# A change to a kernel

A Trainium2 kernel in raw Bass. Each change is traced through the code before it is run; then its result is given, and at the end why.

## The inputs

From the reference program:

~~~python
D_MODEL = 1024
BATCH = 1
SEQ = 256
DEPTH = 1
DEC_BATCH = 1
DEC_SEQ = 1024
PAST_LEN = 256
GRID_W = 64
N_DIR = 2
HG_WIDTH = 512
HG_HEADS = 4
HG_DK = 128
HG_DV = HG_WIDTH // HG_HEADS
HG_CHUNK = 16
LRU_WIDTH = 512
LRU_BLOCKS = 8
LRU_BLOCK = LRU_WIDTH // LRU_BLOCKS
LRU_C = 8.0
CONV_W = 4
CONV_LEFT = 2
D_FF = 4 * D_MODEL
EPS = 1e-6
POS_BASE = 10000.0
HG_QF = N_DIR * HG_HEADS * HG_DK
SPLITS = (HG_QF, 2 * HG_QF, 2 * HG_QF + HG_WIDTH, 2 * HG_QF + 2 * HG_WIDTH,
          2 * HG_QF + 2 * HG_WIDTH + LRU_WIDTH)
IN_COLS = 2 * HG_QF + 2 * HG_WIDTH + 2 * LRU_WIDTH
MIX_WIDTH = HG_WIDTH + LRU_WIDTH
kernel_name = "hybrid_hgrn2_rglru_diffusion_step"
_drawn_inputs = setup_inputs
def setup_inputs(seed: int = 0) -> dict:
    key = jax.random.key(seed)
    ks = jax.random.split(key, 26)
    def nrm(k, shape, s):
        return jax.random.normal(k, shape, jnp.float32) * s
    a8 = jax.random.uniform(ks[20], (DEPTH, N_DIR, LRU_WIDTH), jnp.float32, minval=0.9, maxval=0.999)
    a = a8 ** (1.0 / LRU_C)
    lam = jnp.log(a) - jnp.log1p(-a)
    return {
        'x_prompt': nrm(ks[0], (BATCH, SEQ, D_MODEL), 1.0),
        'x_sample': nrm(ks[1], (DEC_BATCH, DEC_SEQ, D_MODEL), 1.0),
        'c': nrm(ks[2], (DEC_BATCH, D_MODEL), 1.0),
        'state_hgrn': nrm(ks[3], (DEC_BATCH, DEPTH, N_DIR, HG_HEADS, HG_DK, HG_DV), 0.3),
        'state_rglru': nrm(ks[4], (DEC_BATCH, DEPTH, N_DIR, LRU_WIDTH), 0.5),
        'c_ctx': nrm(ks[5], (D_MODEL,), 1.0),
        'w_ada': nrm(ks[6], (DEPTH, D_MODEL, 6 * D_MODEL), 0.5 * D_MODEL ** -0.5),
        'b_ada': nrm(ks[7], (DEPTH, 6 * D_MODEL), 0.02),
        'norm1_gain': 1.0 + nrm(ks[8], (DEPTH, D_MODEL), 0.02),
        'norm2_gain': 1.0 + nrm(ks[9], (DEPTH, D_MODEL), 0.02),
        'w_in': nrm(ks[10], (DEPTH, D_MODEL, IN_COLS), D_MODEL ** -0.5),
        'hg_lb_logits': nrm(ks[11], (DEPTH + 1, N_DIR, HG_HEADS, HG_DK), 0.5),
        'hg_norm_gain': 1.0 + nrm(ks[12], (DEPTH, HG_HEADS, HG_DV), 0.02),
        'conv_w': nrm(ks[13], (DEPTH, CONV_W, LRU_WIDTH), CONV_W ** -0.5),
        'conv_b': nrm(ks[14], (DEPTH, LRU_WIDTH), 0.02),
        'lru_wa': nrm(ks[15], (DEPTH, N_DIR, LRU_BLOCKS, LRU_BLOCK, LRU_BLOCK), LRU_BLOCK ** -0.5),
        'lru_ba': nrm(ks[16], (DEPTH, N_DIR, LRU_WIDTH), 0.02),
        'lru_wx': nrm(ks[17], (DEPTH, N_DIR, LRU_BLOCKS, LRU_BLOCK, LRU_BLOCK), LRU_BLOCK ** -0.5),
        'lru_bx': nrm(ks[18], (DEPTH, N_DIR, LRU_WIDTH), 0.02),
        'lru_lambda': lam,
        'w_out': nrm(ks[21], (DEPTH, MIX_WIDTH, D_MODEL), MIX_WIDTH ** -0.5),
        'w_ff1': nrm(ks[22], (DEPTH, D_MODEL, D_FF), D_MODEL ** -0.5),
        'w_ff2': nrm(ks[23], (DEPTH, D_FF, D_MODEL), D_FF ** -0.5),
        'final_gain': 1.0 + nrm(ks[24], (D_MODEL,), 0.02),
    }
def setup_inputs(seed=0):
    import zlib
    import numpy as np
    out = dict(_drawn_inputs(seed))
    spreads = {}
    factors = {'state_hgrn': 64.0,
     'state_rglru': 3.594,
     'norm1_gain': 3.32,
     'norm2_gain': 18.345,
     'hg_norm_gain': 23.437,
     'lru_ba': 21.96,
     'lru_bx': 8.0,
     'final_gain': 24.529}
    for name, (base, spread) in spreads.items():
        noise = np.random.default_rng([zlib.crc32(name.encode()), seed]).standard_normal(out[name].shape)
        drawn = base * np.exp(spread * noise) if base else spread * noise
        out[name] = __import__('jax').numpy.asarray(drawn.astype(out[name].dtype))
    for name, factor in factors.items():
        out[name] = (out[name] * factor).astype(out[name].dtype)
    return out
~~~

## The kernel

This version passes the check below. Parts that the changes do not touch are left out, as marked.

~~~python
import concourse.bass as bass
from concourse import mybir
from contextlib import ExitStack
F32 = mybir.dt.float32
F32R = mybir.dt.float32r
I32 = mybir.dt.int32
ALU = mybir.AluOpType
ACT = mybir.ActivationFunctionType
P = 128
D_MODEL = 1024
CTX, LAT = 256, 1024
TOKENS = CTX + LAT
GRID_W = 64
KT = D_MODEL // P
IN_BLOCKS, FF_BLOCKS, ADA_BLOCKS = 32, 32, 48
HEADS, DIRS = 4, 2
CHUNKS = TOKENS // P
CTX_CHUNKS = CTX // P
EPS = 1e-6
LRU_C = 8.0
CONV_W, CONV_LEFT = 4, 2
TOK_BLOCKS = ((0, 256), (256, 512), (768, 512))
SEGS = ((0, CTX, 0), (CTX, LAT, 1))
GROUPS = ((0, 2), (2, 4), (6, 4))
T_V, T_GATE, T_Q0, T_F0, T_Q1, T_F1, T_LX, T_LG = range(8)
PER_HEAD = 8
VEC = {}
# ... lines 28 to 32 left out
NVEC = _at
LEVELS = 7
MASKED = 5
MASKS = 1 + DIRS * MASKED
POS_COLS = 4 * (LAT // GRID_W) + 4 * GRID_W
KB = 1024
BASE = 16512
AREA = BASE + 3840
class Ctx:
    pass
def ds(at, n=1):
    return bass.ds(at, n)
def peeled(eng, n, body):
    body(0)
    with eng.Fori(1, n) as i:
        body(i)
def first(i):
    return isinstance(i, int) and i == 0
def is_last(h):
    return isinstance(h, int) and h == HEADS - 1
def wait_apart(g, eng, sem, value):
    eng.wait_ge(sem, value)
    eng.wait_ge(g.constants_ready, 1)
def exact_product(nc, out, w_hi, w_lo, x_hi, x_lo, start, stop):
    nc.tensor.matmul(out, w_lo, x_hi, start=start, stop=False)
    nc.tensor.matmul(out, w_hi, x_lo, start=False, stop=False)
    return nc.tensor.matmul(out, w_hi, x_hi, start=False, stop=stop)
FOLD_STEPS = 7
def modulation_by_fold(ops, eng, g, raw, product, acc, i, step, acc_used, done):
    tiles_before, uses_before = i
    count = tiles_before * FOLD_STEPS
    n = 0
    for c, dst in enumerate((product, raw)):
        ops.tensor_tensor(dst.rearrange("p (k n) -> p k n", k=KT), raw.rearrange("p (k n) -> p k n", k=KT),
                          g.cond_s[:, :, c:c + 1].broadcast_to([P, KT, P]), ALU.mult).then_inc(step, 1)
        n += 1
        for half in (4 * P, 2 * P):
            eng.wait_ge(step, count + n)
            ops.tensor_tensor(dst[:, 0:half], dst[:, 0:half], dst[:, half:2 * half], ALU.add).then_inc(step, 1)
            n += 1
        if c == 0 and not first(uses_before):
            eng.wait_ge(acc_used, uses_before)
        eng.wait_ge(step, count + n)
        ops.tensor_tensor(acc[:, c, :], dst[:, 0:P], dst[:, P:2 * P], ALU.add).then_inc(done if c else step, 1)
        n += 1
    assert n == FOLD_STEPS + 1
def modulation_sum(nc, g, acc, column):
    for c in range(2):
        last = nc.tensor.matmul(column(c), acc[:, c, :], g.ones[:, 0:1], start=True, stop=True)
    return last
def at(nc, name, shape, dtype, kb):
    return nc.alloc_sbuf_tensor_at(name, shape, dtype, offset=AREA + int(kb * KB))
def modulation_and_input(nc, g, a):
    ctx = ExitStack()
    with ctx:
        sem = lambda n: ctx.enter_context(nc.semaphore(n))
# ... lines 89 to 95 left out
        product = at(nc, "fold_product", [P, 2, D_MODEL], F32, 191)
        acc = at(nc, "fold_acc", [P, 2, 2, P], F32, 187)
        consts_in, pos_in, cond_in, cond_ready = sem("consts_in"), sem("pos_in"), sem("cond_in"), sem("cond_ready")
        ada_in = [sem(f"ada_in{j}") for j in range(4)]
        ada_used = [sem(f"ada_used{j}") for j in range(4)]
        fold_step, acc_used = [sem(f"fold_step{j}") for j in range(2)], [sem(f"acc_used{j}") for j in range(2)]
        x_in = [sem(f"x_in{s}") for s in range(2)]
        x_used = [sem(f"x_used{s}") for s in range(2)]
        x_moved = [sem(f"x_moved{s}") for s in range(2)]
        squared = [sem(f"squared{s}") for s in range(2)]
        added_up = [sem(f"added_up{s}") for s in range(2)]
        summed = [sem(f"summed{s}") for s in range(2)]
        mod_ready, setup = sem("mod_ready"), sem("setup")
        n_lat = LAT // (2 * P)
        pos_r = pos[:, 0:4 * 16].rearrange("p (f r) -> p f r", f=4)
        pos_c = pos[:, 64:64 + 4 * 64].rearrange("p (f c) -> p f c", f=4)
        x = g.x_first
        block = ctx.enter_context(nc.Block())
        @block.sync
        def _(sp):
            def load_x(i):
                for s in range(2):
                    sp.wait_ge(x_used[s], i + 1)
                    sp.dma_start(x_tok[:, s, :], a["x_sample"][ds((i * 2 + s) * P, P), :]).then_inc(x_in[s], 16)
            def load_ada(i):
                for j in range(4):
                    if not first(i):
                        sp.wait_ge(ada_used[j], i)
                    sp.dma_start(ada_raw[:, j, :], a["w_ada"][ds(i * 4 + j), :, :].rearrange("a p n -> p (a n)")
                                 ).then_inc(ada_in[j], 16)
            sp.dma_start(g.ident[:, :], a["ident"]).then_inc(consts_in, 16)
            sp.dma_start(x_tok[:, 0, :], a["x_prompt"][0:P, :]).then_inc(x_in[0], 16)
            sp.dma_start(x_tok[:, 1, :], a["x_prompt"][P:2 * P, :]).then_inc(x_in[1], 16)
            load_ada(0)
            load_x(0)
            with sp.Fori(1, n_lat) as i:
                load_x(i)
                load_ada(i)
            for s in range(2):
                sp.dma_start(g.in_ring.raw[:, s, :], a["w_in"][s, :, :]).then_inc(g.in_ring.raw_in[s], 16)
        @block.gpsimd
        def _(pool):
            pool.wait_ge(cond_ready, 1)
            def fold(i):
                pool.wait_ge(ada_in[2], i * 16 + 16)
                modulation_by_fold(nc.gpsimd, pool, g, ada_raw[:, 2, :], product[:, 0, :], acc[:, 0, :, :], (i, i),
                                   fold_step[0], acc_used[0], ada_used[2])
            peeled(pool, n_lat, fold)
        @block.scalar
# ... lines 145 to 162 left out
        def _(pe):
            pe.wait_ge(consts_in, 16)
            def turn(i):
                for s in range(2):
                    pe.wait_ge(x_in[s], i * 16 + 16)
                    if not first(i):
                        pe.wait_ge(x_moved[s], i * 2)
                    for f in range(KT):
                        last = nc.tensor.transpose(g.bank[2 * s + f // 4][:, (f % 4) * P:(f % 4 + 1) * P],
                                                   x_tok[:, s, f * P:(f + 1) * P], g.ident[:, :])
                    last.then_inc(x_used[s], 1)
            def sums(i):
                pe.wait_ge(g.constants_ready, 1)
                for s in range(2):
                    pe.wait_ge(added_up[s], i + 1)
                    nc.tensor.matmul(g.bank[5][:, ds(i * 2 + s)], sq_sum[:, s, :], g.ones[:, 0:1],
                                     start=True, stop=True).then_inc(summed[s], 1)
            def modulation(i):
                for j in range(2):
                    pe.wait_ge(ada_in[j], i * 16 + 16)
                    for k in range(KT):
                        last = nc.tensor.matmul(g.bank[4][:, ds((i * 4 + j) * 2, 2)], ada_raw[:, j, k * P:(k + 1) * P],
                                                cond_s[:, k, :], start=(k == 0), stop=(k == KT - 1))
                    last.then_inc(ada_used[j], 1)
            def folded(i):
                for j in range(2):
                    pe.wait_ge(ada_used[2 + j], i + 1)
                    modulation_sum(nc, g, acc[:, j, :, :], lambda c: g.bank[4][:, ds((i * 4 + 2 + j) * 2 + c)]
                                   ).then_inc(acc_used[j], 1)
            turn(0)
            sums(0)
# ... lines 194 to 204 left out
        def _(dve):
# ... lines 206 to 213 left out
            def add_up(i):
                for s in range(2):
                    dve.wait_ge(squared[s], i + 1)
                    if not first(i):
                        dve.wait_ge(summed[s], i)
                    nc.vector.tensor_reduce(sq_sum[:, s, :], sq[:, s, :, :].rearrange("p k t -> p t k"),
                                            axis=mybir.AxisListType.X, op=ALU.add).then_inc(added_up[s], 1)
# ... lines 221 to 242 left out
            for j in range(2):
                dve.wait_ge(ada_used[j], n_lat)
                dve.wait_ge(acc_used[j], n_lat)
            nc.vector.tensor_tensor(g.mod[:, 0:16, :], g.bank[4][:, 0:32].rearrange("p (j c) -> p j c", c=2),
                                    g.v("b_ada", 0, 16).unsqueeze(2).broadcast_to([P, 16, 2]), ALU.add
# ... lines 248 to 255 left out
class Norm:
    PAIRS = KT // 2
    def __init__(self, nc, g, sem, name, x, gain_amp, shift, weights, source=None):
        self.nc, self.g, self.x, self.gain_amp, self.shift, self.weights, self.source = (
            nc, g, x, gain_amp, shift, weights, source)
        self.tmp = at(nc, name + "tmp", [P, 2, TOKENS], F32, 174)
        self.rstd_all = at(nc, name + "rstd_all", [P, TOKENS], F32, 184)
        self.root = at(nc, name + "root", [P, CHUNKS], F32, 190)
        self.rstd = at(nc, name + "rstd", [P, CHUNKS], F32, 190.125)
        self.rooted, self.rstd_ready, self.spread, self.rstd_all_ready = (
            sem(name + "rooted"), sem(name + "rstd_ready"), sem(name + "spread"), sem(name + "rstd_all_ready"))
        self.scaled = [sem(f"{name}scaled{s}") for s in range(2)]
        self.hi_done = [sem(f"{name}hi_done{s}") for s in range(2)]
        self.lo_done = [sem(f"{name}lo_done{s}") for s in range(2)]
    def wait_tile(self, eng, k):
        eng.wait_ge(self.lo_done[k % 2], len(SEGS) * (k // 2 + 1))
    @staticmethod
    def part(t, k, t0, n):
        return t[:, ds(k), t0:t0 + n].rearrange("p a t -> p (a t)")
    def sync(self, sp):
        for s in range(2):
            sp.dma_start(self.weights.raw[:, s, :], self.source[s, :, :]).then_inc(self.weights.raw_in[s], 16)
    def scalar(self, act):
# ... lines 279 to 281 left out
        for b, (t0, n) in enumerate(TOK_BLOCKS):
            act.wait_ge(self.spread, b + 1)
            nc.scalar.activation(self.rstd_all[:, t0:t0 + n], g.bank[b][:, 0:n], ACT.Copy
                                 ).then_inc(self.rstd_all_ready, 1)
        if self.source is not None:
            for s in range(2):
# ... lines 288 to 294 left out
    def tensor(self, pe):
        nc, g = self.nc, self.g
        pe.wait_ge(self.rstd_ready, 1)
        for b, (c0, kc) in enumerate(GROUPS):
            for c in range(kc):
                last = nc.tensor.matmul(g.bank[b][:, c * P:(c + 1) * P],
                                        self.rstd[:, c0 + c:c0 + c + 1].broadcast_to([P, P]), g.ident[:, :],
                                        start=True, stop=True)
            last.then_inc(self.spread, 1)
    def vector(self, dve):
        nc, g = self.nc, self.g
        dve.wait_ge(self.rooted, 1)
        nc.vector.reciprocal(self.rstd[:, :], self.root[:, :]).then_inc(self.rstd_ready, 1)
        dve.wait_ge(self.rstd_all_ready, len(TOK_BLOCKS))
        def scale(i):
            for s in range(2):
                if not first(i):
                    dve.wait_ge(self.lo_done[s], i * len(SEGS))
                for t0, n, c in SEGS:
                    nc.vector.scalar_tensor_tensor(self.tmp[:, s, t0:t0 + n], self.part(self.x, i * 2 + s, t0, n),
                                                   self.gain_amp(i * 2 + s, c), self.rstd_all[:, t0:t0 + n],
                                                   ALU.mult, ALU.mult).then_inc(self.scaled[s], 1)
        def low(i):
            for s in range(2):
                dve.wait_ge(self.hi_done[s], (i + 1) * len(SEGS))
                for t0, n, c in SEGS:
                    nc.vector.scalar_tensor_tensor(
                        self.part(g.h_lo, i * 2 + s, t0, n), self.tmp[:, s, t0:t0 + n], self.shift(i * 2 + s, c),
                        self.part(g.h_hi, i * 2 + s, t0, n).bitcast(F32), ALU.add, ALU.subtract
                    ).then_inc(self.lo_done[s], 1)
# ... lines 325 to 332 left out
    def first_products(self, pe, banks, signal):
        nc, g, w = self.nc, self.g, self.weights
        for s in range(2):
            pe.wait_ge(w.lo_ready[s], 1)
        for k in range(KT):
            self.wait_tile(pe, k)
            for s in range(2):
                for b, (t0, n) in enumerate(TOK_BLOCKS):
                    last = exact_product(nc, g.bank[banks[3 * s + b]][:, 0:n], w.hi[:, s, k * P:(k + 1) * P],
                                         w.lo[:, s, k * P:(k + 1) * P], g.h_hi[:, k, t0:t0 + n],
                                         g.h_lo[:, k, t0:t0 + n], k == 0, k == KT - 1)
                    if k == KT - 1:
                        last.then_inc(signal(s, b), 1)
def split_weights(nc, act, dve, i, s, ring):
    if act is not None:
        act.wait_ge(ring.raw_in[s], i * 16 + 16)
        if not first(i):
            act.wait_ge(ring.used[s], i)
        nc.scalar.activation(ring.hi[:, s, :], ring.raw[:, s, :], ACT.Copy).then_inc(ring.hi_ready[s], 1)
    if dve is not None:
        dve.wait_ge(ring.hi_ready[s], i + 1)
        nc.vector.tensor_tensor(ring.lo[:, s, :], ring.raw[:, s, :], ring.hi[:, s, :].bitcast(F32),
                                ALU.subtract).then_inc(ring.lo_ready[s], 1)
class Ring:
    def __init__(self, nc, name, kb, sem=None, raw_slots=2):
        if sem is not None:
            two = lambda n: [sem(f"{name}{n}{s}") for s in range(2)]
            self.raw_in, self.hi_ready, self.lo_ready, self.used = two("raw_in"), two("hi_ready"), two("lo_ready"), two("used")
        self.raw = at(nc, name + "raw", [P, raw_slots, D_MODEL], F32, kb)
        kb += 4 * raw_slots
        self.hi = at(nc, name + "hi", [P, 2, D_MODEL], F32R, kb)
        self.lo = at(nc, name + "lo", [P, 2, D_MODEL], F32R, kb + 8)
SLOTS = 3 * PER_HEAD
LEAD = 4
(S_SELF, S_LEVELS, S_HALF32, S_HALF64, S_KEYS, S_ADD, S_ADD2, S_OUT, S_OUT2, S_SUM, S_SPREAD) = (
    0, 1, 6, 7, 8, 9, 10, 11, 12, 13, 14)
S_GATES = 15
EARLY, LATE = (0, 1, 2, 4, 5, 6), (3, 7)
SPLIT_AT = {4: (0, 1), 5: (2, 3), 6: (4, 5)}
S_EARLY = 7
OUT_UNITS = 3 * KT
S_HEAD_SPLIT = S_GATES + 1
S_LATE_WEIGHTS = S_GATES + 3
FIRST_BANKS = (0, 1, 3, 4, 5, 6)
MIX_BANKS = (3, 4, 5, 6, 7)
STATE_ORDER = ((0, 0), (1, 0), (0, 1), (1, 2), (0, 2), (1, 1))
class Banks:
    def __init__(self, sem):
        uses = [("vt", n) for n in range(3)] + [("diag",)]
        uses += [("level", l, d) for l in range(MASKED) for d in range(DIRS)]
        uses += [("half32",), ("half64", 0), ("half64", 1)]
        uses += [("kt", d, n) for d, n in STATE_ORDER] + [("ds", d, n) for d, n in STATE_ORDER]
        uses += [("out", n) for n in range(3)] + [("sum",)] + [("spread", n) for n in range(3)]
        uses += [("lru", d, ax, b) for d in range(DIRS) for ax in range(2) for b in range(3)]
        self.where, self.count = {}, dict.fromkeys(MIX_BANKS, 0)
        for i, name in enumerate(uses):
            b = MIX_BANKS[i % len(MIX_BANKS)]
            self.where[name] = (b, self.count[b])
            self.count[b] += 1
        self.full = {b: sem(f"bank_full{b}") for b in MIX_BANKS}
        self.free = {b: sem(f"bank_free{b}") for b in MIX_BANKS}
    def bank(self, name):
        return self.where[name][0]
    def wait_free(self, eng, h, name):
        b, n = self.where[name]
        eng.wait_ge(self.free[b], h * self.count[b] + n + 1)
    def wait_full(self, eng, h, name):
        b, n = self.where[name]
        eng.wait_ge(self.full[b], h * self.count[b] + n + 1)
    def wait_read(self, eng, h, name):
        b, n = self.where[name]
        eng.wait_ge(self.free[b], h * self.count[b] + n + 2)
    def filled(self, ins, name):
        ins.then_inc(self.full[self.bank(name)], 1)
    def read(self, ins, name):
        ins.then_inc(self.free[self.bank(name)], 1)
def state_steps(d, n):
    c0, k = GROUPS[n]
    steps = []
    for c in (range(c0, c0 + k) if d == 0 else reversed(range(c0, c0 + k))):
        if c == (1, 0)[d]:
            steps.append((c, None))
        elif c != (CHUNKS - 1, CTX_CHUNKS)[d]:
            steps.append((c, c + 1 - 2 * d))
    return steps
def unit_bank(h, u):
    return FIRST_BANKS[u] if first(h) and u < 6 else u % 2
def early_units(step):
    n = SLOTS - S_EARLY
    return range(OUT_UNITS * (step - S_EARLY) // n, OUT_UNITS * (step - S_EARLY + 1) // n) if step >= S_EARLY else ()
STATE_STEPS = sum(len(state_steps(d, n)) - 1 for d, n in STATE_ORDER)
CONV_N = 7
SERIES = 8
SMALL_STEPS = 4 + 2 + 5 + (SERIES - 1) + 4
def small_constants(nc, dve, g, small, done, from_act):
    count = [0]
    def link(ins):
        count[0] += 1
        ins.then_inc(done, 1)
        dve.wait_ge(done, count[0])
    t = lambda i: small[:, i, :]
    vec = nc.vector
    lam = g.vecs[:, VEC["lam"]:VEC["lam"] + 8]
# ... lines 436 to 456 left out
def projections_and_mixers(nc, g, a):
    ctx = ExitStack()
    with ctx:
        ctx.enter_context(nc.cleanup_on_exit())
        sem = lambda n: nc.alloc_semaphore("mx_" + n)
# ... lines 462 to 464 left out
        norm = Norm(nc, g, sem, "norm1_", g.x_first, lambda k, c: g.amp1[:, ds(k), c], lambda k, c: g.m(k, c),
                    g.in_ring)
# ... lines 467 to 496 left out
        early_raw = buf("early_raw", [P, 6, TOKENS], 30)
# ... lines 498 to 505 left out
        ada_in, fold_step, acc_ready, acc_used = sem("ada_in"), sem("fold_step"), sem("acc_ready"), sem("acc_used")
# ... lines 507 to 522 left out
        early_in = [sem(f"early_in{k}") for k in range(6)]
# ... lines 524 to 531 left out
        QK_N = 2 + LEVELS * DIRS * 2
        def qk_count(level, d):
            return 1 + d if level == 0 else 2 + (2 * (level - 1) + d) * 2 + 2
        def turns(eng, project, mix, out):
            def turn(h, last):
                for u in range(SLOTS):
                    project(h, u, last)
                    if u < SLOTS - LEAD:
                        if not first(h):
                            mix(h - 1, u + LEAD)
                    else:
                        mix(h, u + LEAD - SLOTS)
            turn(0, False)
            with eng.Fori(1, HEADS - 1) as h:
                turn(h, False)
            turn(HEADS - 1, True)
            for step in range(LEAD, SLOTS):
                out(step)
                mix(HEADS - 1, step)
        block = ctx.enter_context(nc.Block())
        @block.sync
        def _(sp):
            def load_tile(h, t):
                sp.wait_ge(stored[t % 2], (h * (PER_HEAD // 2) + t // 2) * 16 + 16)
                sp.dma_start(tiles[t][:, :], g.proj[ds(h * PER_HEAD + t), :, :].rearrange("a p n -> p (a n)")
                             ).then_inc(tile_in[t], 16)
            def load_weights(h, j):
                s, i = j % 2, h * (PER_HEAD // 2) + j // 2
                if not first(i):
                    sp.wait_ge(lo_ready[s], i)
                    sp.dma_start(ring.raw[:, s, :], a["w_in"][ds(i * 2 + s), :, :].rearrange("a p n -> p (a n)")
                                 ).then_inc(raw_in[s], 16)
            def load_modulation(n):
                if not first(n):
                    sp.wait_ge(acc_ready, n)
                sp.dma_start(ada_raw[:, :], a["w_ada"][ds(16 + n), :, :].rearrange("a p n -> p (a n)")
                             ).then_inc(ada_in, 16)
            def project(h, u, last):
                if u % 3 == 1:
                    j = u // 3
                    if j + 2 < PER_HEAD:
                        load_weights(h, j + 2)
                    elif not last:
                        load_weights(h + 1, j + 2 - PER_HEAD)
                    if not (last and j == PER_HEAD - 1):
                        load_modulation(h * PER_HEAD + j + 1)
                if u == 11:
                    if first(h):
                        sp.wait_ge(spilled, 16)
                        sp.wait_ge(zeroed, 1)
# ... lines 582 to 585 left out
                if u == 13:
                    load_tile(h, T_F0)
                    if not first(h):
                        sp.wait_ge(head_stored, h * 16)
                    load_tile(h, T_GATE)
# ... lines 591 to 594 left out
            def mix(h, step):
                if step == 5:
                    if not first(h):
                        sp.wait_ge(tile_stored, h * 16)
                    load_tile(h, T_LX)
                    load_tile(h, T_LG)
                    if not first(h):
                        sp.wait_ge(last_stored, h * 32)
                    sp.wait_ge(states_zero, h * 2 + 2)
                    for d, c in ((0, CTX_CHUNKS), (1, CHUNKS - 1)):
                        sp.dma_start(state[d][:, c, :], a["state_hgrn"][d, ds(h), :, :].rearrange("a p n -> p (a n)")
                                     ).then_inc(states_in, 16)
                    for ax, w in enumerate(("lru_wa", "lru_wx")):
                        for half in range(2):
                            part = slice(64 * half, 64 * half + 64)
                            sp.dma_start(lru_w[part, 2 * ax:2 * ax + 2, part],
                                         a[w][:, ds(h * 2 + half), :, :].rearrange("r a d e -> d (r a) e")
                                         ).then_inc(lru_w_in, 16)
                if step == S_OUT2:
                    for d in range(DIRS):
                        bk.wait_read(sp, h, ("ds", d, 0))
                        sp.dma_start(a["new_hgrn"][d, ds(h), :, :].rearrange("a p n -> p (a n)"), last_state[d][:, :]
                                     ).then_inc(last_stored, 16)
                if step == S_GATES and not is_last(h):
                    sp.wait_ge(head_done, h + 1)
                    sp.dma_start(g.mix_out[ds(h), :, :].rearrange("a p n -> p (a n)"), gate[:, :]
                                 ).then_inc(head_stored, 16)
                if step == SLOTS - 1 and not is_last(h):
                    sp.wait_ge(tile_done, h + 1)
                    sp.dma_start(g.mix_out[ds(h + HEADS), :, :].rearrange("a p n -> p (a n)"), lg[:, :]
                                 ).then_inc(tile_stored, 16)
            def out(step):
                if step == LEAD:
                    sp.wait_ge(used[1], IN_BLOCKS // 2)
                    sp.wait_ge(head_stored, (HEADS - 1) * 16)
                    sp.wait_ge(tile_stored, (HEADS - 1) * 16)
                    sp.dma_start(out_raw[:, :], a["w_out"][0, :, :]).then_inc(out_in, 16)
                    for i, k in enumerate(EARLY):
                        sp.dma_start(early_raw[:, i, :], g.mix_out[k, :, :]).then_inc(early_in[i], 16)
                if step == LEAD + 2:
                    sp.wait_ge(acc_ready, IN_BLOCKS)
                    for s in range(2):
                        sp.wait_ge(stored[s], IN_BLOCKS // 2 * 16)
                    sp.dma_start(g.x[:, 0, :], g.x_scratch[:, 0:TOKENS]).then_inc(x_in[0], 16)
                    sp.dma_start(g.x[:, 1:KT, :].rearrange("p k t -> p (k t)"), g.x_scratch[:, TOKENS:KT * TOKENS]
                                 ).then_inc(x_in[1], 16)
                for u in early_units(step):
                    m, b = divmod(u, 3)
                    if b == 0 and m + 1 < KT:
                        sp.wait_ge(out_lo_ready, m + 1)
                        sp.dma_start(out_raw[:, :], a["w_out"][m + 1, :, :]).then_inc(out_in, 16)
                if step == S_HEAD_SPLIT:
                    sp.wait_ge(head_done, HEADS)
                    for j, k in enumerate(LATE):
                        sp.dma_start(late_raw[:, :, j, :], a["w_out"].rearrange("m p (k n) -> p m k n", k=KT)[:, :, k, :]
                                     ).then_inc(late_in, 16)
            load_modulation(0)
            sp.dma_start(masks[:, :, :], a["masks"]).then_inc(const_in, 16)
            sp.dma_start(g.x_scratch, g.x_first[:, :, :].rearrange("p k t -> p (k t)")).then_inc(spilled, 16)
            turns(sp, project, mix, out)
# ... lines 655 to 659 left out
        def _(pool):
            def fold(n):
                pool.wait_ge(ada_in, n * 16 + 16)
                modulation_by_fold(nc.gpsimd, pool, g, ada_raw[:, :], product[:, :], g.fold_acc, (n, n), fold_step,
                                   acc_used, acc_ready)
            peeled(pool, IN_BLOCKS, fold)
        @block.scalar
        def _(act):
            def to_sbuf(h, name, out, columns):
                bk.wait_full(act, h, name)
                bk.read(nc.scalar.activation(out, g.bank[bk.bank(name)][:, 0:columns], ACT.Copy), name)
            def flat(t, c0, kc):
                return t[:, c0:c0 + kc, :].rearrange("p c k -> p (c k)")
            def project(h, u, last):
                j, b = divmod(u, 3)
                s, i = j % 2, h * (PER_HEAD // 2) + j // 2
                t0, n = TOK_BLOCKS[b]
                if b == 0 and not first(i):
                    act.wait_ge(stored[s], i * 16)
                if b < 2:
                    act.wait_ge(unit_full[b], h * PER_HEAD + j + 1)
                else:
                    act.wait_ge(used[s], i + 1)
                nc.scalar.activation(stage[:, s, t0:t0 + n], g.bank[unit_bank(h, u)][:, 0:n], ACT.Copy).then_inc(staged[s], 1)
                if b == 2:
                    act.wait_ge(staged[s], i * 3 + 3)
                    act.dma_start(g.proj[ds(h * PER_HEAD + j), :, :].rearrange("a p n -> p (a n)"), stage[:, s, :]
                                  ).then_inc(stored[s], 16)
                if b == 0 and not (last and j == PER_HEAD - 1) and not (first(h) and j == 0):
                    split_weights(nc, act, None, h * (PER_HEAD // 2) + (j + 1) // 2, 1 - s, ring)
                if u == 17:
                    act.wait_ge(tile_in[T_Q0], h * 16 + 16)
# ... lines 692 to 773 left out
            def out_weights(m):
                act.wait_ge(out_in, m * 16 + 16)
                if m >= 2:
                    act.wait_ge(early_full, 3 * (m - 1))
                nc.scalar.activation(out_hi[:, m % 2, :], out_raw[:, :], ACT.Copy).then_inc(out_hi_ready, 1)
            def out(step):
                for i in SPLIT_AT.get(step - 1, ()):
                    act.wait_ge(early_in[i], 16)
                    nc.scalar.activation(early_hi[:, i, :], early_raw[:, i, :], ACT.Copy).then_inc(early_hi_ready, 1)
                if step == S_EARLY:
                    out_weights(0)
                for u in early_units(step):
                    m, b = divmod(u, 3)
                    if b == 0 and m + 1 < KT:
                        out_weights(m + 1)
                if step == S_HEAD_SPLIT:
                    act.wait_ge(head_done, HEADS)
                    nc.scalar.activation(late_hi[0][:, :], gate[:, :], ACT.Copy).then_inc(late_hi_ready, 1)
                if step == S_LATE_WEIGHTS:
                    act.wait_ge(late_in, 32)
                    nc.scalar.activation(late_w_hi[:, :, :, :], late_raw[:, :, :, :], ACT.Copy
                                         ).then_inc(late_w_hi_ready, 1)
            norm.scalar(act)
            act.wait_ge(small_dve, 3)
            nc.scalar.activation(lb, small[:, 5, :], ACT.Sigmoid).then_inc(small_act, 1)
# ... lines 799 to 812 left out
        def _(pe):
            def blocks(tensor, c, size, j):
                return tensor[:, c * P + size * j:c * P + size * j + size]
            def project(h, u, last):
                j, b = divmod(u, 3)
                s, i = j % 2, h * (PER_HEAD // 2) + j // 2
                t0, n = TOK_BLOCKS[b]
                if not (first(h) and u < 6):
                    if b == 0:
                        pe.wait_ge(lo_ready[s], i + 1)
                    if b == 2:
                        pe.wait_ge(staged[s], i * 3 + 1)
                    elif s == 1:
                        pe.wait_ge(staged[0], i * 3 + b + 2)
                    elif not first(i):
                        pe.wait_ge(staged[1], (i - 1) * 3 + b + 2)
                    for kt in range(KT):
                        ins = exact_product(nc, g.bank[u % 2][:, 0:n], ring.hi[:, s, kt * P:(kt + 1) * P],
                                            ring.lo[:, s, kt * P:(kt + 1) * P], g.h_hi[:, kt, t0:t0 + n],
                                            g.h_lo[:, kt, t0:t0 + n], kt == 0, kt == KT - 1)
                    ins.then_inc(used[s] if b == 2 else unit_full[b], 1)
                if b == 2:
                    pe.wait_ge(acc_ready, h * PER_HEAD + j + 1)
                    modulation_sum(nc, g, g.fold_acc, lambda c: g.bank[2][:, ds((h * PER_HEAD + j) * 2 + c)]
                                   ).then_inc(acc_used, 1)
            def square_scores(h, name):
                d = name[2]
                for c in range(CHUNKS):
                    for j in range(4):
                        ins = nc.tensor.matmul(g.bank[bk.bank(name)][32 * j:32 * j + 32, c * 32:(c + 1) * 32],
                                               blocks(k[d], c, 32, j), blocks(q[d], c, 32, j), start=True, stop=True)
                bk.filled(ins, name)
            def transpose(h, name, src, c0, kc):
                bk.wait_free(pe, h, name)
                for c in range(kc):
                    ins = nc.tensor.transpose(g.bank[bk.bank(name)][:, c * P:(c + 1) * P],
                                              src[:, (c0 + c) * P:(c0 + c + 1) * P], g.ident[:, :])
                bk.filled(ins, name)
            def mix(h, step):
                if step == S_SELF:
                    pe.wait_ge(tile_in[T_V], h * 16 + 16)
                    for n, (c0, kc) in enumerate(GROUPS):
                        transpose(h, ("vt", n), v, c0, kc)
                    bk.wait_free(pe, h, ("diag",))
                    pe.wait_ge(q_ready, h * 2 + 2)
                    pe.wait_ge(kf_ready, h * 4 + 4)
# ... lines 859 to 929 left out
                if step == S_SPREAD:
                    pe.wait_ge(rstd_ready, h + 1)
                    for n, (c0, kc) in enumerate(GROUPS):
                        bk.wait_free(pe, h, ("spread", n))
                        for c in range(kc):
# ... lines 935 to 938 left out
                if S_GATES <= step < S_GATES + 4:
                    d, ax = divmod(step - S_GATES, 2)
                    pe.wait_ge(conv, h * CONV_N + CONV_N)
                    pe.wait_ge(lru_w_in, h * 64 + 64)
                    for n, (t0, tn) in enumerate(TOK_BLOCKS):
                        name = ("lru", d, ax, n)
                        bk.wait_free(pe, h, name)
                        bk.filled(nc.tensor.matmul(g.bank[bk.bank(name)][:, 0:tn], lru_w[:, 2 * ax + d, :],
                                                   xc[:, t0:t0 + tn], start=True, stop=True), name)
            def out(step):
                for u in early_units(step):
                    m, b = divmod(u, 3)
                    t0, n = TOK_BLOCKS[b]
                    if u == 0:
                        pe.wait_ge(staged[1], IN_BLOCKS // 2 * 3)
                        pe.wait_ge(early_lo_ready, 6)
                    if b == 0:
                        pe.wait_ge(out_lo_ready, m + 1)
                    if u >= 2:
                        pe.wait_ge(early_added, u - 1)
                    for i, k in enumerate(EARLY):
                        ins = exact_product(nc, g.bank[u % 2][:, 0:n], out_hi[:, m % 2, k * P:(k + 1) * P],
                                            out_lo[:, m % 2, k * P:(k + 1) * P], early_hi[:, i, t0:t0 + n],
                                            early_lo[:, i, t0:t0 + n], i == 0, i == 5)
                    ins.then_inc(early_full, 1)
            norm.tensor(pe)
            norm.first_products(pe, FIRST_BANKS, lambda s, b: used[s] if b == 2 else unit_full[b])
            turns(pe, project, mix, out)
            pe.wait_ge(late_w_lo_ready, 1)
            pe.wait_ge(late_lo_ready, 2)
            for u in range(OUT_UNITS):
                m, b = divmod(u, 3)
                t0, n = TOK_BLOCKS[b]
                if u >= len(MIX_BANKS):
                    pe.wait_ge(late_added, u + 1 - len(MIX_BANKS))
                for j in range(2):
                    ins = exact_product(nc, g.bank[MIX_BANKS[u % len(MIX_BANKS)]][:, 0:n], late_w_hi[:, m, j, :],
                                        late_w_lo[:, m, j, :], late_hi[j][:, t0:t0 + n], late_lo[j][:, t0:t0 + n],
                                        j == 0, j == 1)
                ins.then_inc(late_full, 1)
            pe.wait_ge(x_sq_added, KT - 1)
            pe.wait_ge(late_added, OUT_UNITS)
            for c in range(CHUNKS):
                ins = nc.tensor.matmul(g.bank[5][:, c:c + 1], sq_sum[:, c * P:(c + 1) * P], g.ones[:, 0:1],
                                       start=True, stop=True)
            ins.then_inc(x_summed, 1)
        @block.vector
        def _(dve):
            def project(h, u, last):
                j, b = divmod(u, 3)
                if b == 0 and not (last and j == PER_HEAD - 1) and not (first(h) and j == 0):
                    split_weights(nc, None, dve, h * (PER_HEAD // 2) + (j + 1) // 2, 1 - j % 2, ring)
                if u == 19:
                    if not first(h):
                        dve.wait_ge(tile_done, h)
                    for d in range(DIRS):
# ... lines 995 to 1024 left out
            def states(h, order):
                for d, n in order:
# ... lines 1027 to 1031 left out
                    todo = state_steps(d, n)
                    for i, (c, into) in enumerate(todo):
                        if i:
                            dve.wait_ge(state_step, h * STATE_STEPS + state_at[d, n] + i)
# ... lines 1036 to 1062 left out
            def scan(h, d):
                dve.wait_ge(gap_root, h * 2 + d + 1)
                dve.wait_ge(ix_ready, h * 2 + d + 1)
                nc.vector.tensor_tensor(ig[d][:, :], ig[d][:, :], sq[:, :], ALU.mult).then_inc(u_ready, 1)
                dve.wait_ge(u_ready, h * 2 + d + 1)
                for t0, tn, c in SEGS:
                    view = lambda t: t[:, t0:t0 + tn] if d == 0 else t[:, t0:t0 + tn][:, ::-1]
                    nc.vector.tensor_tensor_scan(view(r[d]), view(dec), view(ig[d]),
                                                 g.v("h0", h + 4 * d) if c else 0.0, ALU.mult, ALU.add
                                                 ).then_inc(scanned, 1)
# ... lines 1073 to 1142 left out
            def out_weights(m):
                dve.wait_ge(out_hi_ready, m + 1)
                nc.vector.tensor_tensor(out_lo[:, m % 2, :], out_raw[:, :], out_hi[:, m % 2, :].bitcast(F32),
                                        ALU.subtract).then_inc(out_lo_ready, 1)
            def add_to_x(u, bank, added):
                m, b = divmod(u, 3)
                t0, n = TOK_BLOCKS[b]
                xs = g.x[:, m, t0:t0 + n]
                nc.vector.scalar_tensor_tensor(xs, g.bank[bank][:, 0:n], g.m(16 + m, int(b > 0)), xs, ALU.mult, ALU.add
                                               ).then_inc(added, 1)
            def out(step):
                if step == LEAD:
                    dve.wait_ge(acc_used, IN_BLOCKS)
                    nc.vector.tensor_tensor(g.mod[:, 16:48, :], g.bank[2][:, 0:64].rearrange("p (j c) -> p j c", c=2),
                                            g.v("b_ada", 16, 32).unsqueeze(2).broadcast_to([P, 32, 2]), ALU.add
# ... lines 1158 to 1196 left out
            def add_squares(m):
                dve.wait_ge(x_squared, m + 1)
                if m > 1:
                    dve.wait_ge(x_sq_added, m - 1)
                nc.vector.tensor_tensor(sq_sum[:, :], sq_sum[:, :], x_sq[:, m % 2, :], ALU.add).then_inc(x_sq_added, 1)
# ... lines 1202 to 1208 left out
def mlp(nc, g, a):
    ctx = ExitStack()
    with ctx:
        sem = lambda n: ctx.enter_context(nc.semaphore("ff_" + n))
        two = lambda n: [sem(f"{n}{s}") for s in range(2)]
        norm = Norm(nc, g, sem, "norm2_", g.x, lambda k, c: g.amp2[:, ds(k), c], lambda k, c: g.m(24 + k, c),
                    g.up_ring, a["w_ff1"])
# ... lines 1216 to 1225 left out
        DOWN_BANKS = 4
        UNITS = KT * 3
        unit_full = [sem(f"unit_full{u}") for u in range(DOWN_BANKS)]
        unit_added = [sem(f"unit_added{u}") for u in range(DOWN_BANKS)]
        PER = UNITS // DOWN_BANKS
        pairs = FF_BLOCKS // 2
        block = ctx.enter_context(nc.Block())
        def over_pairs(eng, step):
            step(0, 0)
            step(1, 1)
            with eng.Fori(1, (pairs - 2) // 2) as i:
                step(i * 2, 0)
                step(i * 2 + 1, 1)
            step(pairs - 2, 0)
        @block.sync
        def _(sp):
            def load_up(p, s):
                if not first(p):
                    sp.wait_ge(up_lo[s], p)
                sp.dma_start(up.raw[:, s, :], a["w_ff1"][ds(p * 2 + s), :, :].rearrange("a p n -> p (a n)")
                             ).then_inc(up_in[s], 16)
            def load_down(p, s):
                if not (first(p) and s == 0):
                    sp.wait_ge(down_lo, p * 2 + s)
                sp.dma_start(down.raw[:, 0, :], a["w_ff2"][ds(p * 2 + s), :, :].rearrange("a p n -> p (a n)")
                             ).then_inc(down_in, 16)
# ... lines 1252 to 1256 left out
            def step(p, parity):
                for s in range(2):
                    load_up(p + 2, s)
                for s in range(2):
                    load_down(p + 1, s)
# ... lines 1262 to 1266 left out
        def down_weights(p, s, act=None, dve=None):
            if act is not None:
                act.wait_ge(down_in, (p * 2 + s) * 16 + 16)
                if not first(p):
                    act.wait_ge(unit_full[(UNITS - 1) % DOWN_BANKS], p * PER)
                nc.scalar.activation(down.hi[:, s, :], down.raw[:, 0, :], ACT.Copy).then_inc(down_hi, 1)
            else:
                dve.wait_ge(down_hi, p * 2 + s + 1)
                nc.vector.tensor_tensor(down.lo[:, s, :], down.raw[:, 0, :], down.hi[:, s, :].bitcast(F32), ALU.subtract
                                        ).then_inc(down_lo, 1)
# ... lines 1277 to 1304 left out
            def step(p, parity):
                for s in range(2):
                    down_weights(p, s, act=act)
                hidden(p + 1, 1 - parity, act=act)
                for s in range(2):
                    split_weights(nc, act, None, p + 2, s, up)
# ... lines 1311 to 1318 left out
            def add(p, units):
                for u in units:
                    m, b = divmod(u, 3)
                    t0, n = TOK_BLOCKS[b]
                    dve.wait_ge(unit_full[u % DOWN_BANKS], p * PER + u // DOWN_BANKS + 1)
                    xs = g.x[:, m, t0:t0 + n]
                    nc.vector.scalar_tensor_tensor(xs, g.bank[3 + u % DOWN_BANKS][:, 0:n], g.m(40 + m, int(b > 0)), xs,
                                                   ALU.mult, ALU.add).then_inc(unit_added[u % DOWN_BANKS], 1)
# ... lines 1327 to 1330 left out
            def step(p, parity):
                for s in range(2):
                    down_weights(p, s, dve=dve)
                hidden(p + 1, 1 - parity, dve=dve)
                add(p, range(0, 8))
                for s in range(2):
                    split_weights(nc, None, dve, p + 2, s, up)
                add(p, range(8, UNITS))
# ... lines 1339 to 1349 left out
            def up_product(p):
                for s in range(2):
                    pe.wait_ge(up_lo[s], p + 1)
                    for b, (t0, n) in enumerate(TOK_BLOCKS):
                        after_first = isinstance(p, int) and p == 1 and s == 0
                        pe.wait_ge(hid_lo_ready, b + 1 if after_first else (p * 2 + s - 1) * 3 + b + 1)
                        for k in range(KT):
                            last = exact_product(nc, g.bank[b][:, 0:n], up.hi[:, s, k * P:(k + 1) * P],
                                                 up.lo[:, s, k * P:(k + 1) * P], g.h_hi[:, k, t0:t0 + n],
                                                 g.h_lo[:, k, t0:t0 + n], k == 0, k == KT - 1)
                        last.then_inc(up_used[s] if b == 2 else full[b], 1)
# ... lines 1361 to 1379 left out
            def step(p, parity):
                up_product(p + 1)
                down_product(p, parity)
            over_pairs(pe, step)
            down_product(pairs - 1, 1, up)
def output(nc, g, a):
    ctx = ExitStack()
    with ctx:
        sem = lambda n: ctx.enter_context(nc.semaphore("y_" + n))
# ... lines 1389 to 1400 left out
        def _(pe):
            for c in range(CHUNKS):
                if c >= SLOTS_Y:
                    pe.wait_ge(scaled, 2 * (c - SLOTS_Y) + 2)
                for f in range(KT):
                    last = nc.tensor.transpose(banks(c)[f // 4][:, (f % 4) * P:(f % 4 + 1) * P],
                                               g.x[:, f, c * P:(c + 1) * P], g.ident[:, :])
                last.then_inc(turned, 1)
        @block.scalar
        def _(act):
            def square(c):
                act.wait_ge(turned, c + 1)
                for half in range(2):
                    if c:
                        act.wait_ge(squared, 2 * c + half - 1)
                    nc.scalar.activation(squares[:, half, :], banks(c)[half][:, :], ACT.Square,
                                         accum_out=sums[:, c, half:half + 1]).then_inc(squared, 1)
# ... lines 1418 to 1426 left out
            def add(c):
                dve.wait_ge(squared, 2 * c + 2)
                nc.vector.tensor_tensor(total[:, c:c + 1], sums[:, c, 0:1], sums[:, c, 1:2], ALU.add
                                        ).then_inc(totalled, 1)
            def scale(c):
                dve.wait_ge(rstd_ready, c + 1)
                if c >= SLOTS_Y:
                    dve.wait_ge(stored[c % SLOTS_Y], c // SLOTS_Y * 16)
                for half in range(2):
                    part = slice(half * half_d, (half + 1) * half_d)
                    nc.vector.scalar_tensor_tensor(y[:, c % SLOTS_Y, part], banks(c)[half][:, :], rstd[:, c:c + 1],
                                                   gain[:, part], ALU.mult, ALU.mult).then_inc(scaled, 1)
# ... lines 1439 to 1450 left out
        def _(sp):
            sp.dma_start(gain[:, :], a["final_gain"].broadcast_to([P, D_MODEL])).then_inc(gain_in, 16)
            for c in range(CHUNKS):
                t = c * P
                sp.wait_ge(scaled, 2 * c + 2)
                sp.dma_start(a["y_prompt"][t:t + P, :] if t < CTX else a["y_sample"][t - CTX:t - CTX + P, :],
                             y[:, c % SLOTS_Y, :]).then_inc(stored[c % SLOTS_Y], 16)
            for s in range(SLOTS_Y):
                sp.wait_ge(stored[s], 16 * len(range(s, CHUNKS, SLOTS_Y)))
def backbone_step(nc, a):
    g = Ctx()
    low = [BASE]
    def const(name, shape, dtype=F32):
        size = 4
        for n in shape[1:]:
            size *= n
        t = nc.alloc_sbuf_tensor_at(name, shape, dtype, offset=low[0])
        low[0] += (size + 31) // 32 * 32
        assert low[0] <= AREA
        return t
# ... lines 1471 to 1473 left out
    g.fold_acc = const("fold_acc_rest", [P, 2, P])
# ... lines 1475 to 1479 left out
    g.proj = nc.dram_tensor("proj", [IN_BLOCKS, P, TOKENS], F32, kind="Internal").ap()
    g.mix_out = nc.dram_tensor("mix_out", [KT, P, TOKENS], F32, kind="Internal").ap()
    g.x_scratch = nc.dram_tensor("x_scratch", [P, KT * TOKENS], F32, kind="Internal").ap()
    def v(name, i, n=1):
        return g.vecs[:, ds(VEC[name] + i, n)]
# ... lines 1485 to 1487 left out
    with ctx:
        g.constants_ready = ctx.enter_context(nc.semaphore("constants_ready"))
        g.bank = [ctx.enter_context(nc.psum_tensor(f"bank{b}", [P, 512], F32)) for b in range(8)]
        sem = lambda n: ctx.enter_context(nc.semaphore(n))
# ... lines 1492 to 1509 left out
    def table(n):
        angle = np.arange(n, dtype=np.float32)[:, None] * omega
        both = np.concatenate([np.sin(angle), np.cos(angle)], 1)
        return both.reshape(n, 4, P).transpose(2, 1, 0).reshape(P, 4 * n)
    pos = np.concatenate([table(LAT // GRID_W), table(GRID_W)], 1).astype(np.float32)
    return {"ident": np.eye(P, dtype=np.float32), "masks": np.ascontiguousarray(masks), "pos": np.ascontiguousarray(pos)}
def kernel(**inputs):
# ... lines 1517 to 1520 left out
    def column_tiles(m):
        return m.reshape(KT, P, -1, P).transpose(2, 1, 0, 3).reshape(-1, P, KT * P)
    def cols(x):
        return x.reshape(-1, P).T
# ... lines 1525 to 1540 left out
    a = {n[3:]: nc.dram_tensor(n, x.shape, mybir.dt.from_np(x.dtype), kind="ExternalInput").ap()
         for n, x in arrays.items()}
    outs = {"y_prompt": (CTX, D_MODEL), "y_sample": (LAT, D_MODEL), "new_hgrn": (DIRS, HEADS, P, P), "new_lru": (P, 8)}
    for n, shape in outs.items():
        a[n] = nc.dram_tensor("out_" + n, shape, F32, kind="ExternalOutput").ap()
# ... lines 1546 to 1550 left out
~~~

## The check

Each version is built for the chip and then run in the instruction-level simulator with its race detector on. The run must end, and the outputs must be finite and agree with the reference within bounds. A version can fail by a data race, a semaphore race, a deadlock, NaN or inf, wrong values, a read of memory that it has not written, or a refusal by the build. The simulator fills memory that was never written with NaN and refuses most reads of bytes that still belong to an earlier tile.

## Change 1, to the kernel above

~~~diff
--- before.py
+++ after.py
@@ -118,7 +118,7 @@
                     sp.wait_ge(x_used[s], i + 1)
                     sp.dma_start(x_tok[:, s, :], a["x_sample"][ds((i * 2 + s) * P, P), :]).then_inc(x_in[s], 16)
             def load_ada(i):
-                for j in range(4):
+                for j in (2, 3, 0, 1):
                     if not first(i):
                         sp.wait_ge(ada_used[j], i)
                     sp.dma_start(ada_raw[:, j, :], a["w_ada"][ds(i * 4 + j), :, :].rearrange("a p n -> p (a n)")
@@ -368,8 +368,8 @@
     0, 1, 6, 7, 8, 9, 10, 11, 12, 13, 14)
 S_GATES = 15
 EARLY, LATE = (0, 1, 2, 4, 5, 6), (3, 7)
-SPLIT_AT = {4: (0, 1), 5: (2, 3), 6: (4, 5)}
-S_EARLY = 7
+SPLIT_AT = {4: (0,), 5: (1, 2), 6: (3, 4), 7: (5,)}
+S_EARLY = 8
 OUT_UNITS = 3 * KT
 S_HEAD_SPLIT = S_GATES + 1
 S_LATE_WEIGHTS = S_GATES + 3
@@ -629,8 +629,8 @@
                     sp.wait_ge(head_stored, (HEADS - 1) * 16)
                     sp.wait_ge(tile_stored, (HEADS - 1) * 16)
                     sp.dma_start(out_raw[:, :], a["w_out"][0, :, :]).then_inc(out_in, 16)
-                    for i, k in enumerate(EARLY):
-                        sp.dma_start(early_raw[:, i, :], g.mix_out[k, :, :]).then_inc(early_in[i], 16)
+                for i in {LEAD: (0, 1, 2), LEAD + 2: (3, 4, 5)}.get(step, ()):
+                    sp.dma_start(early_raw[:, i, :], g.mix_out[EARLY[i], :, :]).then_inc(early_in[i], 16)
                 if step == LEAD + 2:
                     sp.wait_ge(acc_ready, IN_BLOCKS)
                     for s in range(2):
@@ -831,10 +831,11 @@
                                             ring.lo[:, s, kt * P:(kt + 1) * P], g.h_hi[:, kt, t0:t0 + n],
                                             g.h_lo[:, kt, t0:t0 + n], kt == 0, kt == KT - 1)
                     ins.then_inc(used[s] if b == 2 else unit_full[b], 1)
-                if b == 2:
-                    pe.wait_ge(acc_ready, h * PER_HEAD + j + 1)
-                    modulation_sum(nc, g, g.fold_acc, lambda c: g.bank[2][:, ds((h * PER_HEAD + j) * 2 + c)]
-                                   ).then_inc(acc_used, 1)
+                if b == 2 and not (first(h) and j == 0):
+                    modulation(h * PER_HEAD + j)
+            def modulation(n):
+                pe.wait_ge(acc_ready, n + 1)
+                modulation_sum(nc, g, g.fold_acc, lambda c: g.bank[2][:, ds(n * 2 + c)]).then_inc(acc_used, 1)
             def square_scores(h, name):
                 d = name[2]
                 for c in range(CHUNKS):
@@ -962,6 +963,8 @@
                                             early_lo[:, i, t0:t0 + n], i == 0, i == 5)
                     ins.then_inc(early_full, 1)
             norm.tensor(pe)
+            pe.wait_ge(norm.rstd_all_ready, 3)
+            modulation(0)
             norm.first_products(pe, FIRST_BANKS, lambda s, b: used[s] if b == 2 else unit_full[b])
             turns(pe, project, mix, out)
             pe.wait_ge(late_w_lo_ready, 1)
~~~

### Trace

1. The diff, hunk by hunk.
   - `load_ada` issues slots j in the order 2, 3, 0, 1. It touches `ada_raw[:, j]`, `ada_in[j]` and `ada_used[j]`.
   - `SPLIT_AT` becomes {4:(0,), 5:(1,2), 6:(3,4), 7:(5,)} and `S_EARLY` goes from 7 to 8. This moves the steps of the early splits and of `early_units`.
   - Sync `out`: `early_raw` slots 0-2 load at step 4 and slots 3-5 at step 6, signalled on `early_in[i]`.
   - PE `project`: the modulation sum for n = 0 is skipped, and the rest go through a new `modulation(n)`. This touches bank 2, `g.fold_acc`, `acc_ready` and `acc_used`.
   - PE preamble: a wait for `norm.rstd_all_ready` at 3, then `modulation(0)`, before `first_products`.

2. `load_ada`. For i = 0 there is no wait, so four DMAs go out on four semaphores. For i = 1 the first wait is `ada_used[2]` at 1. It comes from `fold(0)` on GpSimd, which needs `ada_in[2]` at 16, issued in `load_ada(0)`. For i = 3 the wait is `ada_used[2]` at 3, after `fold(2)`. That fold waits `acc_used[0]` at 2, from PE `folded(1)`, which needs `ada_used[2]` at 2 and, for its other slot, `ada_used[3]` at 2; both rest on tiles of trip 1. Could PE be stuck in `modulation(2)` for `ada_in[0]`? Those tiles were issued by `load_ada(2)`, before any wait of trip 3. Each trip depends only on loads of earlier trips, and each slot keeps its own semaphores, so the permutation adds no cycle.

3. The modulation sums, by count. `project` at u = 2, h = 0 passes `first(h) and j == 0` and skips. At u = 5 it runs n = 1, and at u = 23 n = 7. In the loop n = h*8+j, and the last is 31. With the preamble's n = 0 there are 32 sums, in order. `acc_used` still reaches `IN_BLOCKS`, which DVE waits for at `step == LEAD`. The name `modulation` is bound in the PE function before `modulation(0)` runs.

4. Bank 2. Does the early sum hit a bank in use? `norm.tensor` fills banks 0, 1, 2 with the spread rows, and ScalarE reads `g.bank[b][:, 0:n]` for b = 0, 1, 2, one `then_inc(self.rstd_all_ready, 1)` each. The new wait for 3 is met only after the third read, the one of bank 2. The increment is attached to the activation, and the Trainium skill's PSUM page says such updates fire on completion. Columns 0-1 may therefore be overwritten. `FIRST_BANKS` is (0,1,3,4,5,6) and `MIX_BANKS` starts at 3, so neither takes bank 2. Later sums start on other columns: a start clears accumulate bits over the bank but leaves data, and each sum is one complete matmul, so columns 0-1 survive.

5. Can PE wait for ever before `first_products`? `acc_ready` at 1 needs `fold(0)`, which needs `ada_in` at 16. The sync queue's first call is `load_modulation(0)`, with no wait because `first(0)` holds. `fold(0)` skips the `acc_used` wait, and its chain lives on `fold_step`. Nothing there needs a first product. ScalarE reaches `rstd_all_ready` from `spread`, which PE has already posted. DVE's own wait on that semaphore reads a monotone count of 3, and two waiters do no harm.

6. Operands of the moved sum: `g.fold_acc` is the constant "fold_acc_rest", written for both c before `done` fires; `g.ones` was already read by PE in the first phase. Fold 1 waits `acc_used` at 1 before overwriting the accumulator, which is now posted sooner.

7. `early_units` with n = 16. Step 8 gives 0..0, step 9 gives 1,2, step 10 gives 3, step 11 gives 4,5, a middle step 15 gives 10,11, and step 23 gives 22,23. All 24 units are covered once. PE's u = 2 at step 9 waits `early_added` at 1, u = 5 at step 11 waits for 4, and u = 23 waits for 22. In each two-unit step the last unit needs only units of earlier steps added. DVE's loop that does the adding is left out; an add one step behind satisfies these waits.

8. Splits on ScalarE use `step - 1`: step 5 does 0, step 6 does 1,2, step 7 does 3,4, step 8 does 5, then `out_weights(0)` and `out_weights(1)`. All six come before the unit at step 8. PE at u = 0 waits `early_lo_ready` at 6. The old table ended at 6 with `S_EARLY` 7; the new one ends at 7 with 8, the same distance. DVE's split lines are left out and not guessed at.

9. Moved loads. Slots 0-2 precede the splits at steps 5 and 6. Slots 3-5 are issued at sync `out(6)` and wanted at ScalarE `out(7)` (3 and 4) and `out(8)` (5). Sync now has `mix(3, 5)` in front of them, with `states_zero` at 8. Can that close a cycle with ScalarE's wait? Before the change ScalarE at step 7 ran `out_weights(1)`, waiting `out_in` at 32, issued by sync `out(7)`, also behind that same `mix(3, 5)`. So ScalarE at step 7 already depended on it. The new DMAs stand before the `acc_ready` and `stored` waits of step 6.

10. Contents of those loads. `EARLY[3..5]` is 4, 5, 6, rows of `mix_out` written by `tile_stored` DMAs for h = 0, 1, 2. The wait for 48 at `LEAD` stands earlier on the same queue, and so does `used[1]` for the memory of the products. Row 7 is written by nobody then and is not loaded. The signals stay one DMA per semaphore.

11. Is `early_raw` (30 KiB, at 30) overwritten while still read one step longer? `g.x` was already loading at step 6 while old splits 4,5 ran at step 7, so it cannot share those bytes. Out-weight order: ScalarE `out_weights(2)` falls at u = 3, step 10, and waits `early_full` at 3; PE finishes u = 2 at step 9. At u = 6, step 12, it waits for 6, and u = 5 ran at step 11. Sync loads for m+1 wait `out_lo_ready` at m+1, unchanged. Late loads at step 16 wait `head_done` at 4.

12. Weighing. No printed line shows a fault. The riskiest new access is `modulation(0)` into bank 2 while ScalarE may still be reading the spread; `pe.wait_ge(norm.rstd_all_ready, 3)` closes it. The remaining doubt is DVE's unprinted split and add steps, which could tie waits differently after the shift to 8. The forecast is a pass.

Verdict before the run: it passes the check (chance of passing: 86 in 100).

### Result

The version passed the check.

## Why change 1 passed

A near version failed with a data race:

~~~text
PsumBankConflict: PSUM bank conflict (core 0): PE WRITE(bank2) and the earlier Activation READ(bank2) both use PSUM bank 2, partitions 0-31, and nothing orders them: the earlier instruction is Activation instruction #20 and engine PE is only synchronized with Activation instructions through #17.
Prior Instruction I-1265 : ACT Activation wait:S[mx_norm1_spread]>=3 out=[dt.float32@norm1_rstd_all_671_set+768:[[1280, 128], [1, 512]]] in=[dt.float32@bank2_set:[[512, 128], [1, 512]], 0, 1, 0] func=ActivationFunctionType.Copy  update:S[mx_norm1_rstd_all_ready]++1
[cut]
~~~

From that version to this one:

~~~diff
--- before.py
+++ after.py
@@ -964,4 +964,5 @@
                     ins.then_inc(early_full, 1)
             norm.tensor(pe)
+            pe.wait_ge(norm.rstd_all_ready, 3)
             modulation(0)
             norm.first_products(pe, FIRST_BANKS, lambda s, b: used[s] if b == 2 else unit_full[b])
~~~

The easiest place to break is bank 2 ahead of `norm.first_products`. `norm.tensor(pe)` fills banks 0, 1 and 2 with the spread, and ScalarE copies each into `self.rstd_all`. `modulation(0)` then writes `g.bank[2][:, ds(n * 2 + c)]`.

In the kernel before the change, the first sum followed `first_products`. Its `wait_tile` waits for `lo_done`, behind DVE's `dve.wait_ge(self.rstd_all_ready, len(TOK_BLOCKS))`. That chain ordered the bank 2 read before the sum. Moving the sum forward loses it.

The replacement is `pe.wait_ge(norm.rstd_all_ready, 3)`. ScalarE increments that semaphore once per copy for b = 0, 1, 2, so 3 means that the bank 2 copy has completed.

The near version lacks only this line. Its message names the pair: a PE write to bank 2, and Activation instruction #20, which waits `mx_norm1_spread` at 3, reads all 512 columns and raises `mx_norm1_rstd_all_ready`. PE was synchronized only through #17.

The deciding rule comes from the message and the Trainium skill's PSUM page: two engines on one bank and 32-partition quadrant must be ordered, whatever the columns. By that page an unordered overlap can raise `PSUM_COLLISION` on the chip; not run.

The trace in hindsight. The forecast was right. Step 4 decided it: it asked whether ScalarE still reads bank 2 when `modulation(0)` writes, and closed this with the wait for 3. The near version's message confirms that risk. Step 5 rightly found that the early sum needs `fold(0)` and no first product, so the new waits close no cycle.



Steps 7 and 8 left DVE lines unseen, and step 11 inferred the placement of `g.x` from the passing order of loads and splits. The pass settles these for the simulator's run only. One thing was left unsaid: which chain ordered bank 2 before the change, namely `lo_done` behind DVE's wait for `rstd_all_ready`.

To carry over. When a PE write to a PSUM bank is moved ahead of other PE work, list the waits inside the work it now precedes, and check that a wait, direct or through a chain of other engines' waits, still orders every other engine's earlier read of that bank, even where the columns differ.
